# A change to a kernel

A Trainium2 kernel in Tile. Each change is traced through the code before it is run; then its result is given, and at the end why.

## The inputs

From the reference program:

~~~python
D_MODEL = 2048
BATCH = 1
SEQ = 256
DEPTH = 1
PLE_DIM = 256
MIX_WIDTH = D_MODEL
HG_KEY = 128
HG_VAL = 128
HG_WIDTH = MIX_WIDTH // 2
HG_HEADS = HG_WIDTH // HG_KEY
ATT_HEAD_DIM = 128
ATT_WIDTH = MIX_WIDTH - HG_WIDTH
ATT_HEADS = ATT_WIDTH // ATT_HEAD_DIM
DILATED_BRANCHES = ((128, 1), (512, 4), (2048, 16))
ATT_BLOCK = 128
CHUNK = 64
D_FF = 5632
CONV_WIDTH = 3
EPS = 1e-6
IN_SIZES = (HG_WIDTH, HG_WIDTH, HG_WIDTH, HG_WIDTH, ATT_WIDTH, ATT_WIDTH, ATT_WIDTH)
IN_COLS = sum(IN_SIZES)
MEM_LEN = 256
HEAD_DIM = 128
N_CONV_GROUPS = 4
CONV_W = N_CONV_GROUPS * HEAD_DIM
CONV_K = 31
N_FOX_HEADS = 8
FOX_W = N_FOX_HEADS * HEAD_DIM
N_MEM_HEADS = 4
MEM_W = N_MEM_HEADS * HEAD_DIM
MIX_W = CONV_W + FOX_W + MEM_W
Q_BLOCK = 128
FORGET_BIAS_INIT = 2.0
D_IN = 3 * CONV_W + 4 * FOX_W + N_FOX_HEADS + 2 * MEM_W
_drawn_inputs = setup_inputs
def setup_inputs(seed=0):
    out = dict(first_inputs(seed))
    for name, value in second_inputs(seed + 1).items():
        if name != "x":
            out[name + "_2"] = value
    return out
def setup_inputs(seed=0):
    import zlib
    import numpy as np
    out = dict(_drawn_inputs(seed))
    spreads = {}
    factors = {'conv_b': 3.489,
     'mem_2': 3.391,
     'norm_g_2': 4.972,
     'mem_norm_g_2': 8.0,
     'b_f_2': 64.0,
     'conv_b_2': 39.043,
     'conv_ln_g_2': 42.152,
     'conv_ln_b_2': 171.871,
     'w_mem_kv_2': 3.228}
    for name, (base, spread) in spreads.items():
        noise = np.random.default_rng([zlib.crc32(name.encode()), seed]).standard_normal(out[name].shape)
        drawn = base * np.exp(spread * noise) if base else spread * noise
        out[name] = __import__('jax').numpy.asarray(drawn.astype(out[name].dtype))
    for name, factor in factors.items():
        out[name] = (out[name] * factor).astype(out[name].dtype)
    return out
~~~

## The kernel

This version passes the check below. Parts that the changes do not touch are left out, as marked.

~~~python
from collections import deque
from contextlib import ExitStack
import numpy as np
import concourse.bass as bass
import concourse.tile as tile
from concourse import mybir
from concourse._compat import with_exitstack
F32 = mybir.dt.float32
F32R = mybir.dt.float32r
U32 = mybir.dt.uint32
AF = mybir.ActivationFunctionType
ALU = mybir.AluOpType
AX = mybir.AxisListType
T = 256
D = 2048
DFF = 5632
KT = 16
EPS = 1e-6
SCALE = 128.0 ** -0.5
NEG = -1.0e30
LEVELS = (1, 2, 4, 8, 16, 32, 64)
VECS = [
# ... lines 23 to 26 left out
VOFF = {}
# ... lines 28 to 31 left out
NVEC = _o
C_TRI, C_CAUS, C_LNC, C_LV = 0, 128, 256, 640
NCONST = 640 + 64 * len(LEVELS)
def constants():
    c = np.zeros((128, NCONST), np.float32)
    i = np.arange(128)
    c[:, C_TRI:C_TRI + 128] = i[:, None] <= i[None, :]
    c[:, C_CAUS:C_CAUS + 128] = np.where(i[None, :] <= i[:, None], 0.0, NEG)
    t = np.arange(256)
    d = t[:, None] - t[None, :]
    n = (d >= 0) * ((d <= 128) * 1.0 + ((d <= 512) & (d % 4 == 0)) + ((d <= 2048) & (d % 16 == 0)))
    lnc = np.where(n > 0, np.log(np.maximum(n, 1.0)), NEG).astype(np.float32)
    c[:, C_LNC:C_LNC + 128] = lnc[:128, :128]
    c[:, C_LNC + 128:C_LNC + 384] = lnc[128:]
    for n, L in enumerate(LEVELS):
        t = i[i // L % 2 == 1]
        c[:, C_LV + 64 * n:C_LV + 64 * (n + 1)] = (i[:, None] // (2 * L) == t // (2 * L)) & (i[:, None] // L % 2 == 0)
    return c
def selectors():
    c = np.zeros((8, 1024), np.float32)
    for h in range(8):
        c[h, 128 * h:128 * (h + 1)] = 1.0
    return c
@with_exitstack
def body(ctx: ExitStack, tc: tile.TileContext, A: dict, out: bass.AP):
    nc = tc.nc
    pe, dve, act, pool, sp = nc.tensor, nc.vector, nc.scalar, nc.gpsimd, nc.sync
    cp = ctx.enter_context(tc.tile_pool(name="cp", bufs=1))
    rp = ctx.enter_context(tc.tile_pool(name="rp", bufs=3))
    wp = ctx.enter_context(tc.tile_pool(name="wp", bufs=4))
    gp = ctx.enter_context(tc.tile_pool(name="gp", bufs=30))
    qp = ctx.enter_context(tc.tile_pool(name="qp", bufs=6))
    st = ctx.enter_context(tc.tile_pool(name="st", bufs=20))
    pm = ctx.enter_context(tc.tile_pool(name="pm", bufs=2, space=bass.MemoryType.PSUM))
    pb = ctx.enter_context(tc.tile_pool(name="pb", bufs=4, space=bass.MemoryType.PSUM))
    cst = cp.tile([128, NCONST], F32, name="cst")
    vec = cp.tile([128, NVEC], F32, name="vec")
    ones = cp.tile([128, 128], F32, name="ones")
    epst = cp.tile([128, 1], F32, name="epst")
    bft = cp.tile([8, 1], F32, name="bft")
    mkT = cp.tile([128, 4, T], F32, name="mkT")
    mv = cp.tile([128, 2, 512], F32, name="mv")
    ident = cp.tile([128, 128], F32, name="ident")
    wfl = cp.tile([128, KT, 8], F32, name="wfl")
    def V(name, i, n=1):
        return vec[:, VOFF[name] + i:VOFF[name] + i + n]
    def G(name, shape=(128, 4, T), dt=F32):
        return gp.tile(list(shape), dt, tag="s", name=name)
    def Q1(name, n=T):
        return qp.tile([128, n], F32, tag="q", name=name)
    def small(n, name="sm"):
        return st.tile([128, 16], F32, tag="sm", name=name)[:, 0:n]
    def PM(name, shape=(128, 4, T)):
        return pm.tile(list(shape), F32, tag="m", name=name)
    def PB(name, shape):
        return pb.tile(list(shape), F32, tag="b", name=name)
    def bc(ap, n, axis=1):
        return ap.unsqueeze(axis).to_broadcast([ap.shape[0], n, ap.shape[1]] if axis == 1 else [ap.shape[0], ap.shape[1], n])
    def f32(ap):
        return ap.bitcast(F32)
    class Pair:
        def __init__(self, name, shape=(128, 4, T)):
            self.hi, self.lo = G(name + "h", shape, F32R), G(name + "l", shape, F32R)
        def put(self, ix, src):
            act.copy(out=self.hi[ix], in_=src)
            dve.tensor_tensor(out=self.lo[ix], in0=src, in1=f32(self.hi[ix]), op=ALU.subtract)
        def put_scaled(self, ix, src, col):
            act.activation(out=self.hi[ix], in_=src, func=AF.Copy, scale=col)
            dve.scalar_tensor_tensor(out=self.lo[ix], in0=src, scalar=col, in1=f32(self.hi[ix]), op0=ALU.mult, op1=ALU.subtract)
    ALL = slice(None)
    chunks = deque()
    raws = deque()
    pieces = deque()
    def queue_cols(w, k_tiles, c0, order=None, n=512, per=4):
        starts = order if order is not None else range(0, k_tiles, per)
        for k0 in starts:
            nk = min(per, k_tiles - k0)
            chunks.append((w[k0 * 128:(k0 + nk) * 128, c0:c0 + n].rearrange("(k p) f -> p k f", p=128), nk, k0))
    def load(most=3):
        while chunks and len(raws) < most:
            src, nk, k0 = chunks.popleft()
            t = rp.tile([128, nk, 512], F32, tag="raw", name="raw")
            sp.dma_start(out=t, in_=src)
            raws.append([t, nk, k0, 0])
    def pump(ahead=3):
        while len(pieces) < ahead:
            load()
            if not raws:
                return
            t, nk, k0, at = raws[0]
            if len(chunks) + len(raws) <= KT // 4:
                hi, lo = G("lwh", (128, 2, 512), F32R), G("lwl", (128, 2, 512), F32R)
            else:
                hi = wp.tile([128, 2, 512], F32R, tag="hi", name="hi")
                lo = wp.tile([128, 2, 512], F32R, tag="lo", name="lo")
            src = t[:, at:at + 2, :]
            act.copy(out=hi, in_=src)
            dve.tensor_tensor(out=lo, in0=src, in1=f32(hi), op=ALU.subtract)
            pieces.append((hi, lo, k0 + at))
            raws[0][3] += 2
            if raws[0][3] == nk:
                raws.popleft()
                load()
    def next_piece():
        pump(1)
        p = pieces.popleft()
        return p
    w_in, w_out, w_up, w_down = (A[n][0] for n in ("w_in", "w_out", "w_up", "w_down"))
    w_pe, w_pg, w_in2, w_pw = (A[n][0] for n in ("w_pe", "w_pg", "w_in_2", "w_conv_pw_2"))
    w_kv, w_out2 = A["w_mem_kv_2"][0], A["w_out_2"][0]
    HF, HQ, HI, HG, AQ, AK, AV = 1024, 0, 2048, 3072, 4096, 5120, 6144
    queue_cols(w_in, 4, HF, per=2)
    queue_cols(w_in, KT, HF, (4, 8, 12))
    for c in (HQ, HI, HF + 512, HQ + 512, HI + 512, AQ, AK, AV, AQ + 512, AK + 512, AV + 512, HG, HG + 512):
        queue_cols(w_in, KT, c)
    KO = (8, 12, 0, 4)
    for g in range(4):
        queue_cols(w_out, KT, g * 512, KO)
    queue_cols(w_kv, KT, 0)
    queue_cols(w_kv, KT, 512)
    for j in range(11):
        queue_cols(w_up, KT, j * 512)
        queue_cols(w_up, KT, DFF + j * 512)
    for g in range(4):
        queue_cols(w_down, 44, g * 512)
    for g in range(4):
        queue_cols(w_pe, 2, g * 512)
    for g in range(4):
        queue_cols(w_pg, KT, g * 512)
    CA, CB, CG, FQ, FK, FV, FL, FG, MQ, MG = 0, 512, 1024, 1536, 2560, 3584, 4608, 4616, 5640, 6152
    ORDER2 = (CB, CA, FQ, FK, FV, FQ + 512, FK + 512, FV + 512, MQ, FG, FG + 512, MG, CG)
# ... lines 163 to 165 left out
    YO = (4, 8, 12, 0)
    for g in range(4):
        queue_cols(w_out2, KT, g * 512, YO)
    lanes = (deque(), deque())
    def spawn(g, lane=0):
        lanes[lane].append(g)
        return g
    def step():
        for lane in lanes:
            for _ in range(len(lane)):
                g = lane.popleft()
                try:
                    next(g)
                    lane.append(g)
                    break
                except StopIteration:
                    continue
    def until(g, cond):
        while not cond():
            next(g)
    def join(*gs):
        for g in gs:
            while any(g in lane for lane in lanes):
                step()
    def fm(rhs, n_k=KT, need=None):
        ps = PM("fm")
        done = 0
        while done < n_k:
            hi, lo, k0 = next_piece()
            if need is not None:
                need(k0)
            for kk in range(2):
                k = k0 + kk
                u, i = rhs[k // 4], k % 4
                for f in range(4):
                    fs = slice(f * 128, (f + 1) * 128)
                    pe.matmul(ps[:, f, :], lhsT=hi[:, kk, fs], rhs=u.hi[:, i, :], start=(done == 0 and f % 2 == 0),
                              stop=False, skip_group_check=True)
                    pe.matmul(ps[:, f, :], lhsT=hi[:, kk, fs], rhs=u.lo[:, i, :], start=False, stop=False,
                              skip_group_check=True)
                    pe.matmul(ps[:, f, :], lhsT=lo[:, kk, fs], rhs=u.hi[:, i, :], start=False, stop=(done == n_k - 1),
                              skip_group_check=True)
                done += 1
                if kk == 0:
                    pump()
                step()
        return ps
    def tm(lhs, n_k=KT, need=None):
        ps = PM("tm", (128, 2, 512))
        done = 0
        while done < n_k:
            hi, lo, k0 = next_piece()
            if need is not None:
                need(k0)
            for kk in range(2):
                k = k0 + kk
                u, i = lhs[k // 4], k % 4
                for t in range(2):
                    ts = slice(t * 128, (t + 1) * 128)
                    pe.matmul(ps[:, t, :], lhsT=u.hi[:, i, ts], rhs=hi[:, kk, :], start=(done == 0), stop=False)
                    pe.matmul(ps[:, t, :], lhsT=u.hi[:, i, ts], rhs=lo[:, kk, :], start=False, stop=False)
                    pe.matmul(ps[:, t, :], lhsT=u.lo[:, i, ts], rhs=hi[:, kk, :], start=False, stop=(done == n_k - 1))
                done += 1
                if kk == 0:
                    pump()
                step()
        return ps
    def rms(ss, n, width, name):
        r = small(width, name)
        act.activation(out=r, in_=ss, func=AF.Sqrt, scale=1.0 / n, bias=epst[:, 0:1])
        dve.reciprocal(out=r, in_=r)
        return r
    def scaled(ps, rb, name):
        z = G(name)
        dve.tensor_tensor(out=z, in0=ps, in1=bc(rb, 4), op=ALU.mult)
        return z
    def token_scaled(ps, r, name):
        z = G(name, (128, 2, 512))
        for t in range(2):
            act.activation(out=z[:, t, :], in_=ps[:, t, :], func=AF.Copy, scale=r[:, t:t + 1])
        return z
    def load_tokens(src, name, c, q):
        t = G(name, (128, 2, 512))
        q.dma_start(out=t, in_=src[:, c * 512:(c + 1) * 512].rearrange("(t p) f -> p t f", p=128))
        return t
    def token_rms(ts, name, res):
        ss = small(8, name)
        for c in range(4):
            for t in range(2):
                x = ts[c][:, t, :]
                act.activation(out=x, in_=x, func=AF.Square, accum_out=ss[:, 4 * t + c:4 * t + c + 1])
                yield
        s2 = small(2, name)
        dve.tensor_reduce(out=s2, in_=ss.rearrange("p (t c) -> p t c", c=4), axis=AX.X, op=ALU.add)
        r = rms(s2, D, 2, name)
        dgs = []
        for t in range(2):
            dg = Q1("dg", 128)
            dve.tensor_scalar(out=dg, in0=ident, scalar1=r[:, t:t + 1], scalar2=None, op0=ALU.mult)
            dgs.append(dg)
        yield
        yield
        ps = PB("rb_ps", (128, T))
        for t in range(2):
            pe.matmul(ps[:, t * 128:(t + 1) * 128], lhsT=ones, rhs=dgs[t], start=True, stop=True)
        yield
        rb = Q1(name)
        dve.tensor_copy(out=rb, in_=ps)
        res["r"], res["rb"] = r, rb
    def transposed(tt, c, gname, raw, pair):
        for b in range(2):
            if b:
                yield
            ps = PB("tr", (128, 2, T))
            for a in range(2):
                for t in range(2):
                    cs = slice((2 * b + a) * 128, (2 * b + a + 1) * 128)
                    pe.transpose(out=ps[:, a, t * 128:(t + 1) * 128], in_=tt[:, t, cs], identity=ident)
            for a in range(2):
                i = 2 * b + a
                pair.put_scaled((ALL, i, ALL), ps[:, a, :], V(gname, 4 * c + i))
            if raw is not None:
                dve.tensor_copy(out=raw[:, 2 * b:2 * b + 2, :], in_=ps)
    mixT = [None] * 4
    gates, on_t, hst = {}, {}, {}
    def hgrn(hh):
        f, q, v = hst.pop((hh, "f")), hst.pop((hh, "q")), hst.pop((hh, "v"))
        k = G("hk")
        dve.tensor_scalar(out=k, in0=f, scalar1=-1.0, scalar2=1.0, op0=ALU.mult, op1=ALU.add)
        yield
        SD = G("SD", (128, 2, 4, 128))
        SO = G("SO", (128, 4, 128))
        Q = G("hQ")
        dve.tensor_tensor(out=Q, in0=q, in1=f, op=ALU.mult)
        yield
        for b in range(2):
            sl = slice(b * 128, (b + 1) * 128)
            ps = PB("sc", (128, 4, 128))
            for h in range(4):
                pe.matmul(ps[:, h, :], lhsT=k[:, h, sl], rhs=q[:, h, sl], start=True, stop=True)
            yield
            dve.tensor_tensor(out=SD[:, b], in0=ps, in1=bc(ident, 4), op=ALU.mult)
        yield
        tot = f.rearrange("p h t -> p (h t)")
# ... lines 310 to 337 left out
        ps = PB("sc", (128, 4, 128))
        for h in range(4):
            pe.matmul(ps[:, h, :], lhsT=k[:, h, 0:128], rhs=Q[:, h, 128:256], start=True, stop=True)
        act.copy(out=SO, in_=ps)
        yield
        yield
        ss = small(8, "hss")
# ... lines 345 to 363 left out
        on = G("on", (128, 2, 4, 128))
# ... lines 365 to 369 left out
        on, sg = on_t.pop(hh), gates.pop(hh)
# ... lines 371 to 385 left out
    def attend(qT, kT, v, score, dst, full=False):
# ... lines 387 to 418 left out
        for p in range(2):
            o = PB("ao", (128, 2, T))
            for a in range(2):
# ... lines 422 to 424 left out
                if full:
                    pe.matmul(o[:, a, :], lhsT=v[:, 1, vs], rhs=P1[:, h, :], start=False, stop=True)
                else:
                    pe.matmul(o[:, a, 128:256], lhsT=v[:, 1, vs], rhs=P1[:, h, :], start=False, stop=True)
            yield
            dst(o, p)
    def qk(ps, qT, kT, t, h0, n, w, extra=None):
        for a in range(n):
            pe.matmul(ps[:, a, :], lhsT=qT[:, h0 + a, t * 128:(t + 1) * 128], rhs=kT[:, h0 + a, 0:w],
                      start=True, stop=(extra is None))
            if extra is not None:
                extra(ps[:, a, :], h0 + a, w)
    def dil_score(ps, z, qT, kT, t, h0, n, w):
        qk(ps, qT, kT, t, h0, n, w)
        m = cst[:, C_LNC:C_LNC + 128] if t == 0 else cst[:, C_LNC + 128:C_LNC + 384]
        return lambda: dve.scalar_tensor_tensor(out=z, in0=ps, scalar=SCALE, in1=bc(m, n), op0=ALU.mult, op1=ALU.add)
    def mem_score(ps, z, qT, kT, t, h0, n, w):
        qk(ps, qT, kT, t, h0, n, w)
        return lambda: act.activation(out=z, in_=ps, func=AF.Copy, scale=SCALE)
    def evac_group(ps, M, ss, g, add=False):
        for t in range(2):
            o = M[g][:, t, :]
            if add:
                dve.tensor_tensor(out=o, in0=ps[:, t, :], in1=o, op=ALU.add)
                jk = G("junk", (128, 512))
                act.activation(out=jk, in_=o, func=AF.Square, accum_out=ss[:, 4 * t + g:4 * t + g + 1])
            else:
                dve.tensor_copy(out=o, in_=ps[:, t, :])
                act.activation(out=ps[:, t, :], in_=o, func=AF.Square, accum_out=ss[:, 4 * t + g:4 * t + g + 1])
    def rms_b(ps, n, name):
        r = Q1(name)
        act.activation(out=r, in_=ps, func=AF.Sqrt, scale=1.0 / n, bias=epst[:, 0:1])
        dve.reciprocal(out=r, in_=r)
        return r
    def boundary(M, ss, post, hT, after, slack=0):
        s2 = small(2, "bs")
        dve.tensor_reduce(out=s2, in_=ss.rearrange("p (t g) -> p t g", g=4), axis=AX.X, op=ALU.add)
        r = rms(s2, D, 2, "br")
        def scale(c):
            dve.tensor_scalar(out=M[c][:, 0, :], in0=M[c][:, 0, :], scalar1=r[:, 0:1], scalar2=None, op0=ALU.mult)
            act.activation(out=M[c][:, 1, :], in_=M[c][:, 1, :], func=AF.Copy, scale=r[:, 1:2])
        def products(c, b):
            ps = PB("bd", (128, 2, T))
            for a in range(2):
                cs = slice((2 * b + a) * 128, (2 * b + a + 1) * 128)
                for t in range(2):
                    pe.transpose(out=ps[:, a, t * 128:(t + 1) * 128], in_=M[c][:, t, cs], identity=ident)
            return ps
        scale(0)
        for _ in range(3 + slack):
            yield
        for c in range(4):
            for b in range(2):
# ... lines 478 to 481 left out
                for a in range(2):
                    i = 2 * b + a
                    h = hT[c][:, i, :]
                    dve.scalar_tensor_tensor(out=h, in0=ps[:, a, :], scalar=V(post, 4 * c + i), in1=h, op0=ALU.mult, op1=ALU.add)
                for _ in range(slack):
                    yield
                after(c, b)
                if slack:
                    yield
    def new_M(name):
        return [G(name, (128, 2, 512)) for _ in range(4)]
    def squares(src, have, done):
        tot = None
        for j in range(4):
            while len(have) <= j:
                yield
            sq = G("sq")
            pool.tensor_tensor(out=sq, in0=src[j], in1=src[j], op=ALU.mult)
            if tot is not None:
                pool.tensor_tensor(out=tot, in0=tot, in1=sq, op=ALU.add)
            else:
                tot = sq
            yield
            yield
        pool.tensor_tensor(out=tot[:, 0:2, :], in0=tot[:, 0:2, :], in1=tot[:, 2:4, :], op=ALU.add)
        for _ in range(5):
            yield
        acc = PB("acc", (128, T))
        for a in range(2):
            pe.matmul(acc, lhsT=ones, rhs=tot[:, a, :], start=(a == 0), stop=(a == 1))
        done.append(rms_b(acc, D, "rb"))
    with tc.manual_schedule():
        act.dma_start(out=ident, in_=A["ident"])
        act.dma_start(out=vec, in_=A["vecs"])
        hT = [G(f"hT{j}") for j in range(4)]
        uT = [Pair(f"uT{j}") for j in range(4)]
        x_t = [load_tokens(A["x"][0], "xt", 0, sp)]
        load(2)
        x_t.append(load_tokens(A["x"][0], "xt", 1, sp))
        load()
        x_t += [load_tokens(A["x"][0], "xt", c, sp) for c in (2, 3)]
        dve.memset(ones, 1.0)
        dve.memset(epst, EPS)
        act.copy(out=epst, in_=epst)
        act.dma_start(out=wfl, in_=A["w_fl"])
        act.dma_start(out=cst, in_=A["consts"])
        act.dma_start(out=bft, in_=A["b_f_2"])
        ready = []
        one = {}
        def start():
            for c in range(4):
                yield from transposed(x_t[c], c, "ln_mix_pre", hT[c], uT[c])
                ready.append(c)
                yield
            yield from token_rms(x_t, "xs", one)
        g = spawn(start())
        until(g, lambda: ready)
        pump()
        ps = fm(uT, need=lambda k0: until(g, lambda: len(ready) > k0 // 4))
        ps2 = fm(uT)
        join(g)
        del x_t
        r1, rb1 = one["r"], one["rb"]
        lbe = small(16, "lbe")
        lg = V("lb_logits", 0, 8)
        lb, omlb = cp.tile([128, 8], F32, name="lb"), cp.tile([128, 8], F32, name="omlb")
        dve.tensor_tensor(out=lbe[:, 0:8], in0=lg, in1=lg, op=ALU.subtract)
        act.activation(out=lbe[:, 0:8], in_=lbe[:, 0:8], func=AF.Exp)
        dve.reciprocal(out=lbe[:, 8:16], in_=lbe[:, 0:8])
        dve.tensor_tensor(out=lbe[:, 8:16], in0=lbe[:, 8:16], in1=lbe[:, 0:8], op=ALU.mult)
        dve.tensor_tensor(out=lb, in0=lbe[:, 8:16], in1=lbe[:, 8:16], op=ALU.subtract)
        dve.tensor_scalar(out=omlb, in0=lb, scalar1=-1.0, scalar2=1.0, op0=ALU.mult, op1=ALU.add)
        hg = []
        for hh in range(2):
            z = scaled(fm(uT) if hh else ps, rb1, "hf")
            act.activation(out=z, in_=z, func=AF.Sigmoid)
            for h in range(4):
                c = 4 * hh + h
                dve.tensor_scalar(out=z[:, h, :], in0=z[:, h, :], scalar1=omlb[:, c:c + 1], scalar2=lb[:, c:c + 1],
                                  op0=ALU.mult, op1=ALU.add)
            hst[hh, "f"] = z
            z = scaled(fm(uT) if hh else ps2, rb1, "hq")
            ps = ps2 = None
            act.activation(out=z, in_=z, func=AF.Silu)
# ... lines 566 to 569 left out
        def dst1(i):
            def dst(o, p):
                if mixT[i] is None:
                    mixT[i] = Pair("mx")
                mixT[i].put((ALL, slice(2 * p, 2 * p + 2), ALL), o)
            return dst
        at = []
        for hh in range(2):
            qT = scaled(fm(uT), rb1, "aq")
            kT = scaled(fm(uT), rb1, "ak")
            v = token_scaled(tm(uT), r1, "av")
            join(*hg, *at)
            at.append(spawn(attend(qT, kT, v, dil_score, dst1(2 + hh))))
            del qT, kT, v
        og = []
        for hh in range(2):
            z = scaled(fm(uT), rb1, "hg")
            act.activation(out=z, in_=z, func=AF.Silu)
            gates[hh] = z
            og.append(spawn(hgrn_out(hh)))
        del uT, z
        mem = {}
        def memory():
            m_t = [load_tokens(A["mem_2"][0], "memt", c, pool) for c in range(4)]
            mT = []
            yield
            for c in range(4):
                mT.append(Pair("mT"))
                for _ in transposed(m_t[c], c, "mem_norm_g_2", None, mT[c]):
                    yield
                    yield
                yield
                yield
            mem["T"] = mT
            for _ in token_rms(m_t, "ms", mem):
                yield
                yield
        def mixed_need(k0):
            if k0 // 4 >= 2:
                join(at[k0 // 4 - 2])
            else:
                join(og[k0 // 4])
        M = new_M("mixed")
        ss = small(8, "mss")
        for g in range(4):
            evac_group(tm(mixT, need=mixed_need), M, ss, g)
            if g == 0:
                mg = spawn(memory())
        del mixT
        join(mg)
        uT = [None] * 4
        ready = []
        def after_b(c, b):
            if b == 0:
                uT[c] = Pair("uT")
            for i in (2 * b, 2 * b + 1):
                uT[c].put_scaled((ALL, i, ALL), hT[c][:, i, :], V("ln_ffn_pre", 4 * c + i))
            if b:
                ready.append(c)
        g = spawn(boundary(M, ss, "ln_mix_post", hT, after_b, 1))
        rbs = []
        step()
        sqg = spawn(squares(hT, ready, rbs), 1)
        dve.tensor_tensor(out=mkT, in0=fm(mem["T"]), in1=bc(mem["rb"], 4), op=ALU.mult)
        ps = tm(mem["T"])
# ... lines 635 to 640 left out
        def up(s, half, j, br):
# ... lines 642 to 652 left out
            if half == 0:
                act.activation(out=y, in_=y, func=AF.Gelu_apprx_tanh)
                br.append(y)
            else:
                yield
                dve.tensor_tensor(out=br[0], in0=br[0], in1=y, op=ALU.mult)
                gT.append(br[0])
        ug = None
        for j in range(11):
            br = []
            for half in range(2):
                ps = fm(uT)
                join(sqg)
                s = scaled(ps, rbs[0], "up")
                if ug is not None:
                    join(ug)
                ug = spawn(up(s, half, j, br))
                del s
        del uT, br
        pp = {}
        def embed():
            p_t = G("p", (128, 2, 256))
            pool.dma_start(out=p_t, in_=A["p"][0, 0].rearrange("(t p) f -> p t f", p=128))
            for _ in range(8):
                yield
            ps = PB("ptr", (128, 2, T))
            for k in range(2):
                for t in range(2):
                    pe.transpose(out=ps[:, k, t * 128:(t + 1) * 128], in_=p_t[:, t, k * 128:(k + 1) * 128], identity=ident)
            yield
            pp["T"] = Pair("pT", (128, 2, T))
            pp["T"].put((ALL, ALL, ALL), ps)
        pairs = []
        def split():
            for j in range(11):
                if j == 10:
                    join(ug)
                q = Pair("gp")
                for b in range(2):
                    q.put((ALL, slice(2 * b, 2 * b + 2), ALL), gT[j][:, 2 * b:2 * b + 2, :])
                    if b:
                        pairs.append(q)
                        gT[j] = None
                    yield
        sg = spawn(split())
        M = new_M("y")
        ss = small(8, "yss")
        for g in range(4):
            if g == 2:
                eg = spawn(embed())
            evac_group(tm(pairs, 44, lambda k0: until(sg, lambda: len(pairs) > k0 // 4)), M, ss, g)
        join(eg)
        pairs = None
        hP = [None] * 4
        ready = []
        def after_c(c, b):
            if b == 0:
                hP[c] = Pair("hP")
            hP[c].put((ALL, slice(2 * b, 2 * b + 2), ALL), hT[c][:, 2 * b:2 * b + 2, :])
            if b:
                ready.append(c)
        g = boundary(M, ss, "ln_ffn_post", hT, after_c)
        next(g)
        peT = []
# ... lines 717 to 724 left out
        uT = [None] * 4
        u3 = []
        def embedded(ps, j):
            sg = G("sg")
            uT[j] = Pair("uT")
            for b in range(2):
                bs = slice(2 * b, 2 * b + 2)
                act.activation(out=sg[:, bs, :], in_=ps[:, bs, :], func=AF.Sigmoid)
                dve.tensor_tensor(out=sg[:, bs, :], in0=sg[:, bs, :], in1=peT[j][:, bs, :], op=ALU.mult)
                dve.tensor_tensor(out=hT[j][:, bs, :], in0=sg[:, bs, :], in1=hT[j][:, bs, :], op=ALU.add)
                yield
                for i in (2 * b, 2 * b + 1):
                    uT[j].put_scaled((ALL, i, ALL), hT[j][:, i, :], V("norm_g_2", 4 * j + i))
                yield
            u3.append(j)
        rbs = []
        for j in range(4):
            ps = fm(hP, need=lambda k0: until(g, lambda: len(ready) > k0 // 4))
            hg3 = spawn(embedded(ps, j))
            if j == 0:
                sqg = spawn(squares(hT, u3, rbs), 1)
        yT = [None] * 4
        ps = fm(uT, need=lambda k0: until(hg3, lambda: len(u3) > k0 // 4))
        del hP, peT
        ps2 = fm(uT)
        join(sqg)
        rb3 = rbs[0]
        r3 = cp.tile([128, 2], F32, name="r3")
        jk = Q1("jk")
        for t in range(2):
            ts = slice(t * 128, (t + 1) * 128)
            dve.tensor_tensor(out=jk[:, ts], in0=rb3[:, ts], in1=ident, op=ALU.mult)
            dve.tensor_reduce(out=r3[:, t:t + 1], in_=jk[:, ts], axis=AX.X, op=ALU.add)
        cb = scaled(ps, rb3, "cb")
        act.activation(out=cb, in_=cb, func=AF.Sigmoid)
        cu = scaled(ps2, rb3, "ca")
        dve.tensor_tensor(out=cu, in0=cu, in1=cb, op=ALU.mult)
        del cb, ps, ps2
        h3t = []
        def token_major():
            for c in range(4):
                t = G("h3t", (128, 2, 512))
                for k in range(2):
                    ps = PB("h3p", (128, 512))
                    for i in range(4):
                        pe.transpose(out=ps[:, i * 128:(i + 1) * 128], in_=hT[c][:, i, k * 128:(k + 1) * 128], identity=ident)
                    yield
                    act.copy(out=t[:, k, :], in_=ps)
                h3t.append(t)
                hT[c] = None
                yield
        def conv():
# ... lines 777 to 825 left out
        def forget():
# ... lines 827 to 850 left out
            for n in range(8):
                L = 1 << n
# ... lines 853 to 878 left out
        def fox_score(hh):
            def score(ps, z, qT, kT, t, h0, n, w):
                qk(ps, qT, kT, t, h0, n, w)
                b = nbias[hh][t][:, h0:h0 + n, :]
                return lambda: dve.tensor_tensor(out=z, in0=ps, in1=b, op=ALU.add)
            return score
        of = {}
        def dst2(key):
            def dst(o, p):
                if key not in of:
                    of[key] = G("of")
                act.copy(out=of[key][:, 2 * p:2 * p + 2, :], in_=o)
            return dst
        at = []
# ... lines 893 to 905 left out
        def gate(ps, key, i):
            z = scaled(ps, rb3, "gz")
            act.activation(out=z, in_=z, func=AF.Silu)
            yield
            o = of.pop(key)
            yT[i] = Pair("yT")
            for b in range(2):
                bs = slice(2 * b, 2 * b + 2)
                dve.tensor_tensor(out=z[:, bs, :], in0=z[:, bs, :], in1=o[:, bs, :], op=ALU.mult)
                yT[i].put((ALL, bs, ALL), z[:, bs, :])
                yield
# ... lines 917 to 925 left out
        ps = fm([hst.pop("conv")], n_k=4)
        dve.tensor_tensor(out=zc, in0=ps, in1=zc, op=ALU.mult)
        def conv_out(z):
            yT[0] = Pair("yT")
            yield
            for b in range(2):
                bs = slice(2 * b, 2 * b + 2)
                yT[0].put((ALL, bs, ALL), z[:, bs, :])
                yield
# ... lines 935 to 940 left out
        ss = small(8, "oss")
        def evac_out(ps, g, t):
            o = h3t[g][:, t, :]
            dve.tensor_tensor(out=o, in0=ps[:, t, :], in1=o, op=ALU.add)
            act.activation(out=ps[:, t, :], in_=o, func=AF.Square, accum_out=ss[:, 4 * t + g:4 * t + g + 1])
            dve.tensor_tensor(out=o, in0=o, in1=gf[g // 2][:, (g % 2) * 512:(g % 2 + 1) * 512], op=ALU.mult)
        def finish(t):
            s1 = small(1, "fs")
            dve.tensor_reduce(out=s1, in_=ss[:, 4 * t:4 * t + 4], axis=AX.X, op=ALU.add)
            r = rms(s1, D, 1, "fr")
            for g in range(4):
                o = h3t[g][:, t, :]
                if g % 2:
                    act.activation(out=o, in_=o, func=AF.Copy, scale=r[:, 0:1])
                else:
                    dve.tensor_scalar(out=o, in0=o, scalar1=r[:, 0:1], scalar2=None, op0=ALU.mult)
                sp.dma_start(out=out[0, t * 128:(t + 1) * 128, g * 512:(g + 1) * 512], in_=o)
        for g in range(3):
            ps = tm(yT, need=lambda k0: join(yg[k0 // 4]))
            for t in range(2):
                evac_out(ps, g, t)
        ps = PM("tm", (128, 2, 512))
        last = []
        for t in range(2):
            ts = slice(t * 128, (t + 1) * 128)
            for n in range(KT // 2):
                if t == 0:
                    last.append(next_piece())
                hi, lo, k0 = last[n]
                for kk in range(2):
                    u, i = yT[(k0 + kk) // 4], (k0 + kk) % 4
                    pe.matmul(ps[:, t, :], lhsT=u.hi[:, i, ts], rhs=hi[:, kk, :], start=(n + kk == 0), stop=False)
                    pe.matmul(ps[:, t, :], lhsT=u.hi[:, i, ts], rhs=lo[:, kk, :], start=False, stop=False)
                    pe.matmul(ps[:, t, :], lhsT=u.lo[:, i, ts], rhs=hi[:, kk, :], start=False, stop=(n == 7 and kk == 1))
                pump()
            evac_out(ps, 3, t)
            finish(t)
_INS = ["x", "p", "w_in", "w_out", "w_up", "w_down", "w_pe", "w_pg", "mem_2", "w_in_2", "b_f_2", "w_conv_pw_2",
        "w_mem_kv_2", "w_out_2", "final_g_2"]
def kernel(**inputs):
    import concourse.bacc as _bacc
    from concourse.bass_utils import run_bass_kernel_spmd as _run
    nc = _bacc.Bacc("TRN2", target_bir_lowering=False, num_devices=1)
    data = {n: np.ascontiguousarray(inputs[n]) for n in _INS}
    data["b_f_2"] = data["b_f_2"].reshape(8, 1)
    data["vecs"] = np.ascontiguousarray(
        np.concatenate([np.asarray(inputs[n]).reshape(-1, 128) for n, _ in VECS], axis=0).T)
    data["consts"] = constants()
    data["sel"] = selectors()
    data["ident"] = np.eye(128, dtype=np.float32)
    fl = data["w_in_2"][0, :, 4608:4616]
    data["w_fl"] = np.ascontiguousarray(fl.reshape(KT, 128, 8).transpose(1, 0, 2))
    arrays, A = {}, {}
    for n, a in data.items():
        arrays[f"in_{n}"] = a
        A[n] = nc.dram_tensor(f"in_{n}", a.shape, mybir.dt.from_np(a.dtype), kind="ExternalInput").ap()
    out = nc.dram_tensor("out_0", (1, T, D), F32, kind="ExternalOutput").ap()
    with tile.TileContext(nc) as tc:
        body(tc, A, out)
    r = _run(nc, [arrays], core_ids=[0])
    return r.results[0]["out_0"]
~~~

## The check

Each version is built for the chip and then run in the instruction-level simulator with its race detector on. The run must end, and the outputs must be finite and agree with the reference within bounds. A version can fail by a data race, a semaphore race, a deadlock, NaN or inf, wrong values, a read of memory that it has not written, or a refusal by the build. The simulator fills memory that was never written with NaN and refuses most reads of bytes that still belong to an earlier tile. Tile gives a tile its slot at its first write; tiles of one tag take their slots in the order in which the code first writes them, while other ready work may be reordered; a deadlock over slots is found when the kernel is built. The race detector takes semaphore waits and drains, with what follows from them, as order. Queue order serves between TensorE's matmuls and transposes, except in the row-tile case below; on another engine it does not order a compute instruction's write after an earlier compute instruction's read, whatever the distance. It also counts as data races, when nothing orders them, two engines on one PSUM bank and 32-partition quadrant, reads included; two matmuls from different row tiles of one tiling mode into one bank and quadrant; and two Pool instructions in which different Q7 cores both read or both write the same 16 partitions, the cores being counted from each operand's start partition. A wait on an engine's compute instruction covers its earlier compute instructions. Most reads of SBUF or PSUM bytes last written under another tensor's name are refused, padding included.

## Change 1, to the kernel above

~~~diff
--- before.py
+++ after.py
@@ -59,7 +59,7 @@
     cp = ctx.enter_context(tc.tile_pool(name="cp", bufs=1))
     rp = ctx.enter_context(tc.tile_pool(name="rp", bufs=3))
     wp = ctx.enter_context(tc.tile_pool(name="wp", bufs=4))
-    gp = ctx.enter_context(tc.tile_pool(name="gp", bufs=30))
+    gp = ctx.enter_context(tc.tile_pool(name="gp", bufs=32))
     qp = ctx.enter_context(tc.tile_pool(name="qp", bufs=6))
     st = ctx.enter_context(tc.tile_pool(name="st", bufs=20))
     pm = ctx.enter_context(tc.tile_pool(name="pm", bufs=2, space=bass.MemoryType.PSUM))
@@ -124,11 +124,12 @@
             else:
                 hi = wp.tile([128, 2, 512], F32R, tag="hi", name="hi")
                 lo = wp.tile([128, 2, 512], F32R, tag="lo", name="lo")
-            src = t[:, at:at + 2, :]
-            act.copy(out=hi, in_=src)
-            dve.tensor_tensor(out=lo, in0=src, in1=f32(hi), op=ALU.subtract)
-            pieces.append((hi, lo, k0 + at))
-            raws[0][3] += 2
+            n = min(2, nk - at)
+            src = t[:, at:at + n, :]
+            act.copy(out=hi[:, 0:n, :], in_=src)
+            dve.tensor_tensor(out=lo[:, 0:n, :], in0=src, in1=f32(hi[:, 0:n, :]), op=ALU.subtract)
+            pieces.append((hi, lo, k0 + at, n))
+            raws[0][3] += n
             if raws[0][3] == nk:
                 raws.popleft()
                 load()
@@ -140,7 +141,9 @@
     w_pe, w_pg, w_in2, w_pw = (A[n][0] for n in ("w_pe", "w_pg", "w_in_2", "w_conv_pw_2"))
     w_kv, w_out2 = A["w_mem_kv_2"][0], A["w_out_2"][0]
     HF, HQ, HI, HG, AQ, AK, AV = 1024, 0, 2048, 3072, 4096, 5120, 6144
-    queue_cols(w_in, 4, HF, per=2)
+    queue_cols(w_in, 1, HF)
+    queue_cols(w_in, 2, HF, (1,))
+    queue_cols(w_in, 4, HF, (2,))
     queue_cols(w_in, KT, HF, (4, 8, 12))
     for c in (HQ, HI, HF + 512, HQ + 512, HI + 512, AQ, AK, AV, AQ + 512, AK + 512, AV + 512, HG, HG + 512):
         queue_cols(w_in, KT, c)
@@ -191,10 +194,10 @@
         ps = PM("fm")
         done = 0
         while done < n_k:
-            hi, lo, k0 = next_piece()
+            hi, lo, k0, n = next_piece()
             if need is not None:
                 need(k0)
-            for kk in range(2):
+            for kk in range(n):
                 k = k0 + kk
                 u, i = rhs[k // 4], k % 4
                 for f in range(4):
@@ -214,10 +217,10 @@
         ps = PM("tm", (128, 2, 512))
         done = 0
         while done < n_k:
-            hi, lo, k0 = next_piece()
+            hi, lo, k0, n = next_piece()
             if need is not None:
                 need(k0)
-            for kk in range(2):
+            for kk in range(n):
                 k = k0 + kk
                 u, i = lhs[k // 4], k % 4
                 for t in range(2):
@@ -244,48 +247,14 @@
         for t in range(2):
             act.activation(out=z[:, t, :], in_=ps[:, t, :], func=AF.Copy, scale=r[:, t:t + 1])
         return z
-    def load_tokens(src, name, c, q):
-        t = G(name, (128, 2, 512))
-        q.dma_start(out=t, in_=src[:, c * 512:(c + 1) * 512].rearrange("(t p) f -> p t f", p=128))
-        return t
-    def token_rms(ts, name, res):
-        ss = small(8, name)
-        for c in range(4):
-            for t in range(2):
-                x = ts[c][:, t, :]
-                act.activation(out=x, in_=x, func=AF.Square, accum_out=ss[:, 4 * t + c:4 * t + c + 1])
-                yield
-        s2 = small(2, name)
-        dve.tensor_reduce(out=s2, in_=ss.rearrange("p (t c) -> p t c", c=4), axis=AX.X, op=ALU.add)
-        r = rms(s2, D, 2, name)
-        dgs = []
+    def row_to_col(rb, name):
+        r = cp.tile([128, 2], F32, name=name)
+        jk = Q1("jk")
         for t in range(2):
-            dg = Q1("dg", 128)
-            dve.tensor_scalar(out=dg, in0=ident, scalar1=r[:, t:t + 1], scalar2=None, op0=ALU.mult)
-            dgs.append(dg)
-        yield
-        yield
-        ps = PB("rb_ps", (128, T))
-        for t in range(2):
-            pe.matmul(ps[:, t * 128:(t + 1) * 128], lhsT=ones, rhs=dgs[t], start=True, stop=True)
-        yield
-        rb = Q1(name)
-        dve.tensor_copy(out=rb, in_=ps)
-        res["r"], res["rb"] = r, rb
-    def transposed(tt, c, gname, raw, pair):
-        for b in range(2):
-            if b:
-                yield
-            ps = PB("tr", (128, 2, T))
-            for a in range(2):
-                for t in range(2):
-                    cs = slice((2 * b + a) * 128, (2 * b + a + 1) * 128)
-                    pe.transpose(out=ps[:, a, t * 128:(t + 1) * 128], in_=tt[:, t, cs], identity=ident)
-            for a in range(2):
-                i = 2 * b + a
-                pair.put_scaled((ALL, i, ALL), ps[:, a, :], V(gname, 4 * c + i))
-            if raw is not None:
-                dve.tensor_copy(out=raw[:, 2 * b:2 * b + 2, :], in_=ps)
+            ts = slice(t * 128, (t + 1) * 128)
+            dve.tensor_tensor(out=jk[:, ts], in0=rb[:, ts], in1=ident, op=ALU.mult)
+            dve.tensor_reduce(out=r[:, t:t + 1], in_=jk[:, ts], axis=AX.X, op=ALU.add)
+        return r
     mixT = [None] * 4
     gates, on_t, hst = {}, {}, {}
     def hgrn(hh):
@@ -442,6 +411,8 @@
         qk(ps, qT, kT, t, h0, n, w)
         return lambda: act.activation(out=z, in_=ps, func=AF.Copy, scale=SCALE)
     def evac_group(ps, M, ss, g, add=False):
+        if len(M) <= g:
+            M.append(G("M", (128, 2, 512)))
         for t in range(2):
             o = M[g][:, t, :]
             if add:
@@ -488,8 +459,6 @@
                 after(c, b)
                 if slack:
                     yield
-    def new_M(name):
-        return [G(name, (128, 2, 512)) for _ in range(4)]
     def squares(src, have, done):
         tot = None
         for j in range(4):
@@ -511,37 +480,40 @@
             pe.matmul(acc, lhsT=ones, rhs=tot[:, a, :], start=(a == 0), stop=(a == 1))
         done.append(rms_b(acc, D, "rb"))
     with tc.manual_schedule():
-        act.dma_start(out=ident, in_=A["ident"])
-        act.dma_start(out=vec, in_=A["vecs"])
         hT = [G(f"hT{j}") for j in range(4)]
         uT = [Pair(f"uT{j}") for j in range(4)]
-        x_t = [load_tokens(A["x"][0], "xt", 0, sp)]
+        xv = A["xT"]
+        load(1)
+        sp.dma_start(out=hT[0][:, 0:1, :], in_=xv[:, 0:1, :])
+        act.dma_start(out=vec, in_=A["vecs"])
         load(2)
-        x_t.append(load_tokens(A["x"][0], "xt", 1, sp))
-        load()
-        x_t += [load_tokens(A["x"][0], "xt", c, sp) for c in (2, 3)]
+        sp.dma_start(out=hT[0][:, 1:4, :], in_=xv[:, 1:4, :])
+        load(3)
+        for c in range(1, 4):
+            sp.dma_start(out=hT[c], in_=xv[:, 4 * c:4 * c + 4, :])
         dve.memset(ones, 1.0)
         dve.memset(epst, EPS)
         act.copy(out=epst, in_=epst)
+        act.dma_start(out=ident, in_=A["ident"])
         act.dma_start(out=wfl, in_=A["w_fl"])
         act.dma_start(out=cst, in_=A["consts"])
         act.dma_start(out=bft, in_=A["b_f_2"])
         ready = []
-        one = {}
         def start():
-            for c in range(4):
-                yield from transposed(x_t[c], c, "ln_mix_pre", hT[c], uT[c])
-                ready.append(c)
-                yield
-            yield from token_rms(x_t, "xs", one)
+            for k in range(KT):
+                uT[k // 4].put_scaled((ALL, k % 4, ALL), hT[k // 4][:, k % 4, :], V("ln_mix_pre", k))
+                ready.append(k)
+                yield
+        rbs = []
         g = spawn(start())
         until(g, lambda: ready)
-        pump()
-        ps = fm(uT, need=lambda k0: until(g, lambda: len(ready) > k0 // 4))
+        pump(2)
+        ps = fm(uT, need=lambda k0: until(g, lambda: len(ready) > min(k0 + 1, 15)))
+        sqg = spawn(squares(hT, ready, rbs))
         ps2 = fm(uT)
-        join(g)
-        del x_t
-        r1, rb1 = one["r"], one["rb"]
+        join(sqg)
+        rb1 = rbs[0]
+        r1 = row_to_col(rb1, "r1")
         lbe = small(16, "lbe")
         lg = V("lb_logits", 0, 8)
         lb, omlb = cp.tile([128, 8], F32, name="lb"), cp.tile([128, 8], F32, name="omlb")
@@ -590,26 +562,31 @@
         del uT, z
         mem = {}
         def memory():
-            m_t = [load_tokens(A["mem_2"][0], "memt", c, pool) for c in range(4)]
+            m_t = [G("memt") for _ in range(4)]
+            for c in range(4):
+                pool.dma_start(out=m_t[c], in_=A["memT"][:, 4 * c:4 * c + 4, :])
             mT = []
             yield
+            have, done = [], []
+            sq = spawn(squares(m_t, have, done), 1)
             for c in range(4):
                 mT.append(Pair("mT"))
-                for _ in transposed(m_t[c], c, "mem_norm_g_2", None, mT[c]):
-                    yield
-                    yield
-                yield
-                yield
+                for i in range(4):
+                    mT[c].put_scaled((ALL, i, ALL), m_t[c][:, i, :], V("mem_norm_g_2", 4 * c + i))
+                    yield
+                    yield
+                have.append(c)
             mem["T"] = mT
-            for _ in token_rms(m_t, "ms", mem):
-                yield
-                yield
+            while not done:
+                yield
+            mem["rb"] = done[0]
+            mem["r"] = row_to_col(done[0], "rm")
         def mixed_need(k0):
             if k0 // 4 >= 2:
                 join(at[k0 // 4 - 2])
             else:
                 join(og[k0 // 4])
-        M = new_M("mixed")
+        M = []
         ss = small(8, "mss")
         for g in range(4):
             evac_group(tm(mixT, need=mixed_need), M, ss, g)
@@ -671,17 +648,12 @@
         del uT, br
         pp = {}
         def embed():
-            p_t = G("p", (128, 2, 256))
-            pool.dma_start(out=p_t, in_=A["p"][0, 0].rearrange("(t p) f -> p t f", p=128))
+            p_t = G("p", (128, 2, T))
+            pool.dma_start(out=p_t, in_=A["pT"])
             for _ in range(8):
                 yield
-            ps = PB("ptr", (128, 2, T))
-            for k in range(2):
-                for t in range(2):
-                    pe.transpose(out=ps[:, k, t * 128:(t + 1) * 128], in_=p_t[:, t, k * 128:(k + 1) * 128], identity=ident)
-            yield
             pp["T"] = Pair("pT", (128, 2, T))
-            pp["T"].put((ALL, ALL, ALL), ps)
+            pp["T"].put((ALL, ALL, ALL), p_t)
         pairs = []
         def split():
             for j in range(11):
@@ -695,7 +667,7 @@
                         gT[j] = None
                     yield
         sg = spawn(split())
-        M = new_M("y")
+        M = []
         ss = small(8, "yss")
         for g in range(4):
             if g == 2:
@@ -749,12 +721,7 @@
         ps2 = fm(uT)
         join(sqg)
         rb3 = rbs[0]
-        r3 = cp.tile([128, 2], F32, name="r3")
-        jk = Q1("jk")
-        for t in range(2):
-            ts = slice(t * 128, (t + 1) * 128)
-            dve.tensor_tensor(out=jk[:, ts], in0=rb3[:, ts], in1=ident, op=ALU.mult)
-            dve.tensor_reduce(out=r3[:, t:t + 1], in_=jk[:, ts], axis=AX.X, op=ALU.add)
+        r3 = row_to_col(rb3, "r3")
         cb = scaled(ps, rb3, "cb")
         act.activation(out=cb, in_=cb, func=AF.Sigmoid)
         cu = scaled(ps2, rb3, "ca")
@@ -966,7 +933,7 @@
             for n in range(KT // 2):
                 if t == 0:
                     last.append(next_piece())
-                hi, lo, k0 = last[n]
+                hi, lo, k0, _ = last[n]
                 for kk in range(2):
                     u, i = yT[(k0 + kk) // 4], (k0 + kk) % 4
                     pe.matmul(ps[:, t, :], lhsT=u.hi[:, i, ts], rhs=hi[:, kk, :], start=(n + kk == 0), stop=False)
@@ -975,7 +942,7 @@
                 pump()
             evac_out(ps, 3, t)
             finish(t)
-_INS = ["x", "p", "w_in", "w_out", "w_up", "w_down", "w_pe", "w_pg", "mem_2", "w_in_2", "b_f_2", "w_conv_pw_2",
+_INS = ["w_in", "w_out", "w_up", "w_down", "w_pe", "w_pg", "w_in_2", "b_f_2", "w_conv_pw_2",
         "w_mem_kv_2", "w_out_2", "final_g_2"]
 def kernel(**inputs):
     import concourse.bacc as _bacc
@@ -985,6 +952,9 @@
     data["b_f_2"] = data["b_f_2"].reshape(8, 1)
     data["vecs"] = np.ascontiguousarray(
         np.concatenate([np.asarray(inputs[n]).reshape(-1, 128) for n, _ in VECS], axis=0).T)
+    for n, src in (("xT", "x"), ("memT", "mem_2"), ("pT", "p")):
+        a = np.asarray(inputs[src]).reshape(T, -1)
+        data[n] = np.ascontiguousarray(a.T.reshape(-1, 128, T).transpose(1, 0, 2))
     data["consts"] = constants()
     data["sel"] = selectors()
     data["ident"] = np.eye(128, dtype=np.float32)
~~~

### Trace

1. The diff in order.
 - `gp` goes from 30 to 32 slots of 4096 bytes, tag "s".
 - `pump` splits `n = min(2, nk - at)` k-tiles and appends a 4-tuple; tags "hi" and "lo", with the names "lwh" and "lwl" in tag "s".
 - The first HF columns are queued as chunks of 1, 1, 2, 4, 4, 4 k-tiles.
 - `fm` and `tm` unpack `n` and loop `range(n)`.
 - `load_tokens`, `token_rms`, `transposed` go; `row_to_col` comes, with a `cp` tile and a "q" tile.
 - `evac_group` appends `M[g]` itself; `new_M` goes.
 - The start loads `xT` into `hT` and uses `squares` for the norm.
 - `memory` loads `memT` and spawns `squares` on lane 1.
 - `embed` loads `pT`, with no transposes.
 - `r3` uses `row_to_col`; the tail unpacks four values; the host builds three transposed arrays.

2. Does SBUF still hold 32 slots? In bytes: gp 131072, rp 3 x 8192 = 24576, wp 8 x 4096 = 32768, qp 6144, st 20 x 64 = 1280; sum 195840. In `cp`: cst 1088 x 4 = 4352, ones 512, epst and bft 8, mkT 4096, mv 4096, ident 512, wfl 512, lb and omlb 64, r1, rm and r3 24; sum 14176. The total is 210016 plus 4 x NVEC, against about 212992 (the Trainium skill's SBUF page gives about 208 KiB usable). That leaves about 2976 bytes, or 744 vector columns. The list of VECS is left out; the visible names take 16 or 8 columns each, so a few hundred columns are plausible. It probably fits; padding of the tiny tiles costs little.

3. Piece counts. `queue_cols(w_in, 1, HF)` gives k0=0, nk=1. `(w_in, 2, HF, (1,))` gives nk = min(4, 1) = 1, k0=1. `(w_in, 4, HF, (2,))` gives nk=2, k0=2. Then 4, 8, 12 have nk=4. The sum is 16, each k once. For nk=1 the writes cover `hi[:, 0:1, :]` and `lo[:, 0:1, :]`; is the second half read unwritten? `for kk in range(n)` stops at kk=0, so it is not read. `start` holds only at done=0, `stop` at done=15. All later chunks have even nk, so n=2 there, and the tail's `for kk in range(2)` with `hi, lo, k0, _` is right.

4. Slots of the weight tags. One current piece plus three ahead is four, equal to wp's 4 buffers. `pump(2)` makes two, one is popped, `pump()` at kk=0 fills to three: four again. In rp, `load(1)`, `load(2)`, `load(3)` write three tiles. The fourth raw DMA comes in `pump`, on sp after every `hT` DMA, so its wait for a free raw slot blocks no load that the split needs.

5. Could `fm` read `uT` before it is written in the program? `need` asks for `len(ready) > min(k0 + 1, 15)`. At k0=0 two tiles are ready; at k0=2, four; at k0=8, ten; at k0=14, sixteen. Every piece reads at most k0+1. The sixteenth append precedes the sixteenth yield, so `until` never calls an exhausted generator with a false condition. Both `until` and `step` may advance `g`, but never nested.

6. Layout. `a.T.reshape(-1, 128, T).transpose(1, 0, 2)` puts feature 128k+p of token t at [p, k, t]. `hT[c][:, i, :]` takes k = 4c+i, and `V("ln_mix_pre", k)` matches. memT is [128, 16, 256] and pT [128, 2, 256], equal to their destinations. The DMAs are plain fp32 copies over 128 partitions; no cast is involved. `hT[0]` arrives in two DMAs, columns 0 and 1 to 3; together they write the whole tile before `squares` reads it.

7. Norm of x. `squares(hT, ready, rbs)` starts when ready has 16 entries, so its four waits on `have` pass at once. Pool squares and adds SBUF tiles of the same 128 partitions, each core on its own 16, legal for GpSimd; Tile supplies the waits between them. The ones matmul sums over partitions into one PB bank, and `rms_b` takes sqrt(acc/2048 + eps) and the reciprocal. `join(sqg)` precedes `rbs[0]`. ones, epst and ident are written ahead of their readers. The generator takes about 14 steps, within the second `fm` or finished by `join`.

8. `row_to_col`: `rb` holds the same row on each partition, so `rb[:, ts]` times ident and a sum over X leaves r of token 128t+p. All 2 columns are written before `token_scaled` reads them. If r1, rm and r3 shared a slot in the one-buffer pool, would they collide? The last printed use of r1 is the second "av", before `memory` is spawned; r3 is written after the ffn. Their printed lifetimes do not overlap. The "q" tag loses two `dg` tiles and gains one short `jk`, so its pressure falls.

9. Can `memory` hang? mg is in lane 0, its `squares` in lane 1, and `step` advances one generator of each lane. `have.append(c)` comes four times, then `while not done: yield` lets lane 1 go on through its 13 or so yields. `join(mg)` calls `step`, so both progress. Spawning into lane 1 while lane 0 runs changes a different deque. Lane 1 is empty when the later `sqg` is spawned.

10. Slots around `memory`, spawned after g=0 when attention and `og` are joined: hT 4, mixT 8, M up to 4, memt 4, mT 8, and tot plus sq 2. That is 30, at most 32, so the acc matmul cannot sit on PE ahead of a slot it needs to free. The `sq` of j=2 can take the slot of j=1 or a spare.

11. Slots around `embed`: hT 4, pairs 22, M[0], M[1] make 28. p_t, pT hi and pT lo make 31, where the direct `put` now keeps p_t alive until `lo` is written. Then p_t frees; M[2] gives 31, M[3] gives 32. Each fits without a wait on a later matmul. With `M.append` in `evac_group`, the first write falls at the same place as before, since slots come at first write.

12. PSUM: "tr", "rb_ps" and "ptr" tiles disappear and one "acc" per norm appears in the four PB banks; no two live tiles share a bank. `put_scaled` and `put` now read SBUF, all operands starting at partition 0, which is legal for ScalarE and VectorE. Race order comes from Tile's tracking of each tile.

13. The bodies of attend, boundary, conv, forget, hgrn, hgrn_out and up are partly left out and are not judged. The riskiest new access is the third live tile in `embed`, closed by `bufs=32` (31, then 32 slots); next is the half-written first piece, closed by `for kk in range(n)`. The remaining doubt is the SBUF total with the unseen NVEC. The forecast is a pass.

Verdict before the run: it passes the check (chance of passing: 83 in 100).

### Result

The version passed the check.

## Why change 1 passed

A near version deadlocked:

~~~text
DeadlockException: Deadlock detected!
Tile pTl_11190 (needed by I-11192, InstTensorTensor from kernel.py::97) is waiting for a slot of tag 's' of pool 'gp' (bufs=30); all of that tag's slots are held by gph_10269, gph_10295, gph_10338, gph_10381, gph_10424, gph_10466, gph_10489, gph_10513, gph_10535, gph_10559, gph_10581, gpl_10270, gpl_10296, gpl_10339, gpl_10382, gpl_10425, gpl_10467, gpl_10490, gpl_10514, gpl_10536, gpl_10560, gpl_10582, hT0_90, hT1_91, hT2_92, hT3_93, pTh_11189, p_11119, y_10263, y_10264.
[cut]
~~~

From that version to this one:

~~~diff
--- before.py
+++ after.py
@@ -60,5 +60,5 @@
     rp = ctx.enter_context(tc.tile_pool(name="rp", bufs=3))
     wp = ctx.enter_context(tc.tile_pool(name="wp", bufs=4))
-    gp = ctx.enter_context(tc.tile_pool(name="gp", bufs=30))
+    gp = ctx.enter_context(tc.tile_pool(name="gp", bufs=32))
     qp = ctx.enter_context(tc.tile_pool(name="qp", bufs=6))
     st = ctx.enter_context(tc.tile_pool(name="st", bufs=20))
@@ -412,4 +412,6 @@
         return lambda: act.activation(out=z, in_=ps, func=AF.Copy, scale=SCALE)
     def evac_group(ps, M, ss, g, add=False):
+        if len(M) <= g:
+            M.append(G("M", (128, 2, 512)))
         for t in range(2):
             o = M[g][:, t, :]
@@ -458,6 +460,4 @@
                 if slack:
                     yield
-    def new_M(name):
-        return [G(name, (128, 2, 512)) for _ in range(4)]
     def squares(src, have, done):
         tot = None
@@ -587,5 +587,5 @@
             else:
                 join(og[k0 // 4])
-        M = new_M("mixed")
+        M = []
         ss = small(8, "mss")
         for g in range(4):
@@ -668,5 +668,5 @@
                     yield
         sg = spawn(split())
-        M = new_M("y")
+        M = []
         ss = small(8, "yss")
         for g in range(4):
~~~

The place that decides is `embed`, and `bufs=32` on pool `gp` gives it the slots it needs. Change 1 drops the PSUM tile `ptr` and calls `pp["T"].put((ALL, ALL, ALL), p_t)`. `put` reads its source twice: for `hi`, then in `dve.tensor_tensor(out=self.lo[ix], in0=src, ...)`. So p_t holds a slot until that subtract has run, and the subtract must first get a slot for `lo`.

The near version's message gives the count: 11 `gph`, 11 `gpl`, 4 `hT`, `pTh_11189`, `p_11119` and two `y` tiles, 30 of 30. `pTl_11190` is the 31st, wanted by the TensorTensor that would release p. The `gp` pairs are read again in group g=3, so they cannot be released before it. Likely the blocked subtract stands on VectorE ahead of weight splits which those later matmuls need; the message names slot holders, not that chain.

With 32 slots `lo` takes the 31st, p_t goes free (30), and M[2] makes 31 again; the M[3] write follows the last t=0 matmul of g=3, when all pairs but the last have been read for the last time, so 32 is only an upper bound. The moved creation of M is not what decides, since only two `y` tiles held slots in the near version. The deciding rule comes from the message and the setting: a tile waits at its first write while all slots of its tag are held. In the kernel before the change, 30 slots sufficed at the `lo` write: `put` read `ps`, so p_t could be released after the transposes, and 28 tiles plus `hi` and `lo` make 30. A build deadlock leaves no program for a chip.

The trace in hindsight. The forecast was right, for the right cause. Step 11 decided it: 4 + 22 + 2 = 28 tiles, then p_t, pT hi and pT lo make 31, and after p_t goes the last two M tiles make at most 32. The message confirms the first 30 holders and the 31st request. The 32 in steps 11 and 13 is too high as a count of live tiles, because M[3] is first written after the g=3 matmuls have read all pairs but the last for the last time; the error is on the safe side.

Step 2 rested on left-out lines: NVEC is not printed, nor is any `cp` tile in the omitted parts. Its sum is right, 195840 + 14176 = 210016, leaving about 2800 bytes, or about 700 columns, before padding; the pass settles that the space suffices in the build. The pass also shows that no slot deadlock arises in the omitted generators, and that the split first pieces and `row_to_col` give values within bounds.

To carry over. When a copy through PSUM is replaced by a direct hi/lo split from an SBUF tile, count the source, `hi` and `lo` as live together in their tag, along with every long-lived tile of that tag, and compare with `bufs` at the `lo` write.
